# A change to a kernel

A Trainium2 kernel in raw Bass. Each change is traced through the code before it is run; then its result is given, and at the end why.

## The inputs

From the reference program:

~~~python
D_MODEL = 1024
BATCH = 1
SEQ = 512
DEPTH = 2
N_A = DEPTH // 2
N_B = DEPTH - N_A
RET_HEADS = 4
RET_QK_DIM = D_MODEL // RET_HEADS
RET_V_DIM = 2 * RET_QK_DIM
RET_V_TOTAL = RET_HEADS * RET_V_DIM
RET_CHUNK = 128
A_IN_WIDTH = 2 * D_MODEL + 2 * RET_V_TOTAL
SWA_HEAD_DIM = 64
SWA_Q_HEADS = D_MODEL // SWA_HEAD_DIM
SWA_KV_HEADS = SWA_Q_HEADS // 8
SWA_GROUP = SWA_Q_HEADS // SWA_KV_HEADS
SWA_Q_WIDTH = SWA_Q_HEADS * SWA_HEAD_DIM
KV_WIDTH = SWA_KV_HEADS * SWA_HEAD_DIM
WINDOW = 128
BLOCK = 128
REL_BUCKETS = 32
REL_MAX_DIST = 128
EPS = 1e-6
DEPTH_2 = 1
D_MIX = D_MODEL
MLA_HEADS = 4
MLA_NOPE = 128
MLA_ROPE = 64
MLA_QK = MLA_NOPE + MLA_ROPE
MLA_V = 128
MLA_Q_LORA = 384
MLA_KV_LORA = 256
DIFF_HEADS = 4
DIFF_DQK = 64
DIFF_DV = 2 * DIFF_DQK
IN_MLA = MLA_Q_LORA + MLA_KV_LORA + MLA_ROPE
IN_DIFF_Q = DIFF_HEADS * 2 * DIFF_DQK
IN_DIFF_V = DIFF_HEADS * DIFF_DV
IN_COLS = IN_MLA + 2 * IN_DIFF_Q + IN_DIFF_V
ROPE_THETA = 10000.0
Q_BLOCK = 128
RMS_EPS = 1e-6
def setup_inputs(seed=0):
    out = dict(first_inputs(seed))
    for name, value in second_inputs(seed + 1).items():
        if name != "x":
            out[name + "_2"] = value
    return out
def setup_inputs(seed=0):
    import zlib
    import numpy as np
    out = dict(_drawn_inputs(seed))
    spreads = {}
    factors = {'kv_norm_g': 8.0,
     'k_norm_g': 8.0,
     'b_norm_g': 8.0,
     'b_q_norm_g': 8.0,
     'b_sinks': 6.701,
     'ada_b_2': 4.533,
     'norm1_g_2': 8.0,
     'mla_q_lat_g_2': 22.472,
     'mla_w_q_up_2': 5.953,
     'mla_kv_lat_g_2': 24.598,
     'mla_w_kv_up_2': 3.583,
     'mla_q_g_2': 25.12,
     'mla_k_g_2': 8.0,
     'diff_q_g_2': 64.0,
     'diff_k_g_2': 64.0,
     'diff_lq1_2': 64.0,
     'diff_lk1_2': 64.0,
     'diff_lq2_2': 200.0,
     'diff_lk2_2': 8.0,
     'diff_subln_g_2': 200.0,
     'norm2_g_2': 8.0,
     'peer_w_q_2': 3.006,
     'peer_sub_keys_2': 3.026,
     'peer_u_2': 3.343,
     'peer_v_2': 3.0}
    for name, (base, spread) in spreads.items():
        noise = np.random.default_rng([zlib.crc32(name.encode()), seed]).standard_normal(out[name].shape)
        drawn = base * np.exp(spread * noise) if base else spread * noise
        out[name] = __import__('jax').numpy.asarray(drawn.astype(out[name].dtype))
    for name, factor in factors.items():
        out[name] = (out[name] * factor).astype(out[name].dtype)
    return out
~~~

## The kernel

This version passes the check below. Parts that the changes do not touch are left out, as marked.

~~~python
from collections import namedtuple
from contextlib import ExitStack
import numpy as np
import concourse.bass as bass
from concourse import mybir
F32 = mybir.dt.float32
U32 = mybir.dt.uint32
F32R = mybir.dt.float32r
F16 = mybir.dt.float16
ALU = mybir.AluOpType
ACT = mybir.ActivationFunctionType
AX = mybir.AxisListType
P = 128
T = 512
NT = T // P
D = 1024
KD = D // P
NB = 8
BANK = 512
# ... lines 20 to 32 left out
PEER_H, NKEYS, TOPK = 8, 128, 16
# ... lines 34 to 36 left out
GATHERED = 2
DENSE = NT - GATHERED
DT = DENSE * P
PAIR = 2
STEPS = NKEYS // PAIR
REGIONS = 4
RKEYS = NKEYS // REGIONS
RSTEPS = STEPS // REGIONS
# ... lines 45 to 48 left out
NE = DENSE
HEAD_STEPS = STEPS // PEER_H
# ... lines 51 to 62 left out
PIECE = 1024
NPIECE = 4
NEXPERTS = 8
# ... lines 66 to 135 left out
    for half in range(2):
# ... lines 137 to 166 left out
        for half in range(2) if v >= SWA_OUT and v % 2 else ():
# ... lines 168 to 171 left out
        for half in range(2) if t == 2 else ():
# ... lines 173 to 259 left out
    for n, what, at, heads, width in ((0, "ql", 0, 1, Q_LAT), (1, "kvl", 0, 1, KV_LAT), (1, "kpe", KV_LAT, 1, ROPE),
                                      (2, "dq", 0, 8, ROPE), (3, "dk", 0, 8, ROPE)):
# ... lines 262 to 267 left out
def network(nc, ins, out):
# ... lines 269 to 313 left out
    with ExitStack() as ctx:
# ... lines 315 to 318 left out
        def sem(name):
            return ctx.enter_context(nc.semaphore(name))
        xres = sb("xres", [P, NT, D])
        ring = sb("ring", [P, 3 * NPIECE * PIECE])
# ... lines 323 to 369 left out
        w_hi = [parts(f"w_hi{q}", "ring", (NPIECE + 2 * q) * PIECE, PIECE) for q in range(NPIECE)]
        w_lo = [parts(f"w_lo{q}", "ring", (NPIECE + 2 * q + 1) * PIECE, PIECE) for q in range(NPIECE)]
        x_hi = parts("x_hi", "hT", 0, KD, T)
        x_lo = {"a": parts("x_lo_a", "xres", 0, KD, T), "b": parts("x_lo_b", "work", 4096, KD, T),
# ... lines 374 to 381 left out
        gates = tables[:, 0:2048].rearrange("p (a d) -> p a d", a=2)
# ... lines 383 to 385 left out
        a_x, a_sq = W(8192, NT, D), W(20480, NT, D)
# ... lines 387 to 389 left out
        b_kvT, b_qT, b_xn, b_qn = W(0, KD, T), W(0, KD, T), W(16384, NT, D), W(8192, NT, D)
# ... lines 391 to 396 left out
        c_xn = W(0, NT, D)
# ... lines 398 to 414 left out
        d_xn, d_qT = W(4096, NT, D), W(23552, 4, DT)
        d_s = [W(5120 + g * DT, DENSE, NKEYS) for g in range(PEER_H)] + \
              [W(2048 + g * DT, DENSE, NKEYS) for g in range(PEER_H)]
# ... lines 418 to 427 left out
        late_s = xres[:, :, :].rearrange("p t (f u n) -> p (t f) u n", u=GATHERED, n=NKEYS)
        keys = W(20480, 2 * PEER_H, NKEYS)
        kept = [hT[:, k, 0:GATHERED * P] for k in range(KD)]
        iT, jT = xres[:, 0, 0:P].bitcast(F16), xres[:, 0, P:2 * P].bitcast(F16)
        gT = [xres[:, 0, 2 * P:3 * P].bitcast(F16), xres[:, 0, 3 * P:4 * P].bitcast(F16)]
        by_slot = lambda v: v[:, 0:GATHERED * SLOTS].rearrange("p (h u k) -> p h u k", u=GATHERED, k=TOPK)
        eidx = by_slot(consts[:, NKEYS:NKEYS + GATHERED * SLOTS].bitcast(U32))
        g_late = by_slot(consts[:, NKEYS + GATHERED * SLOTS:NKEYS + 2 * GATHERED * SLOTS])
        r_a, r_coef = by_slot(kept[5]), by_slot(kept[6])
        e_sum = kept[7][:, 0:GATHERED * PEER_H].rearrange("p (h u) -> p h u", u=GATHERED)
        e_inv = kept[7][:, 16:16 + GATHERED * PEER_H].rearrange("p (h u) -> p h u", u=GATHERED)
        r_y = [tables[:, 0:D], hT[:, 0:4, 0:GATHERED * P]]
        LateRanking = namedtuple("LateRanking", "rank eq sums sel")
        def late_places(place):
            def Y(at, *dims):
                n = int(np.prod(dims))
                v = place[:, at:at + n]
                return v.rearrange("p (a b) -> p a b", b=dims[-1]) if len(dims) == 2 else \
                    v.rearrange("p (a b c) -> p a b c", b=dims[1], c=dims[2]) if len(dims) == 3 else v
            n, k = GATHERED, GATHERED * TOPK
            return LateRanking(
                rank=Ranking(
                    scr=Y(0, 2 * n, NKEYS), cand=Y(512, n, SUMS), cscr=Y(784, n, SUMS), eq=None,
                    v=Y(1056, 2, n, TOPK), idxf=Y(1120, 2, n, TOPK), idx=Y(1184, 2, n, TOPK).bitcast(U32),
                    pos=Y(1248, 3, k).bitcast(U32), posf=Y(1344, 2, k), past=Y(1408, k)),
                eq=[Y(0, k, TOPK), Y(512, k, TOPK)], sums=Y(1440, n, TOPK), sel=Y(1472, 2, n, TOPK))
        late = [late_places(W(14336, 2048))] + [late_places(ring[:, 10240:12288])] * (PEER_H - 1)
        d_h2 = tables[:, 2048:4096].rearrange("p (t d) -> p t d", d=D)
        grid = W(0, RSTEPS, RSTEPS, PAIR * BATCH).rearrange("p x y (j t) -> p x y j t", t=BATCH)
        u_ring, v_ring = W(16384, 2, PAIR, KD, P), W(20480, 2, PAIR, D)
        twins = lambda v: v.bitcast(F16).rearrange("p (g n t) -> p g n t", g=BATCH // TWIN, t=TWIN)
        i_cols = consts[:, NKEYS + 2 * GATHERED * SLOTS:NKEYS + 2 * GATHERED * SLOTS + DT]
        wide_iota = consts[:, 0:NKEYS * TWIN // 2].bitcast(F16).rearrange("p (i t) -> p i t", t=TWIN)
        hot_i = [twins(ring[:, 8192 + b * 1024:8192 + (b + 1) * 1024]) for b in range(2)]
        hot_j = [[twins(v) for v in vs] for vs in ((ysum[:, 0:256], ysum[:, 256:512]), (spare[:, 0:256], spare[:, 256:512]))]
        g_rest = spare[:, 0:DT]
        experts = [W(8192 + r * 2 * D, 2 * D) for r in range(4)] + \
                  [ring[:, r * 2 * D:(r + 1) * 2 * D] for r in range(4)] + [ring[:, 8192:10240]]
        def row_place(slot):
            return slot if slot <= NEXPERTS else (slot - 1) % NEXPERTS
        def landings(slot):
            return 1 if slot <= NEXPERTS else (slot - 1) // NEXPERTS + 1
        def place_user_before(slot):
            return slot - (NEXPERTS + 1 if slot <= 2 * NEXPERTS else NEXPERTS)
        first_places = [experts[6], ring[:, 10240:12288]]
        first_u = [v.rearrange("p (j k i) -> p j k i", j=PAIR, k=KD) for v in first_places]
        u_slots = [u_ring[:, s] for s in range(2)]
        act_hot = [twins(v) for v in (experts[7][:, 0:D], experts[7][:, D:2 * D], experts[7][:, 0:D])]
# ... lines 476 to 481 stand in the diff
        piece_loaded = [sem(f"piece_loaded{s}") for s in range(NPIECE)]
        w_high = sem("w_high")
        w_split = sem("w_split")
        w_used = sem("w_used")
        x_high = sem("x_high")
        kvT_even = sem("kvT_even")
        kvT_odd = sem("kvT_odd")
        o_high = sem("o_high")
        x_low = sem("x_low")
        x_again = sem("x_again")
        x_loaded = [sem(f"x_loaded{t}") for t in range(NT)]
        const_loaded = sem("const_loaded")
        ret_loaded = sem("ret_loaded")
        row_loaded = sem("row_loaded")
        gate_bias = sem("gate_bias")
        bias_kept = sem("bias_kept")
        bias_loaded = sem("bias_loaded")
        made = sem("made")
        sq_done = sem("sq_done")
        ms_done = sem("ms_done")
        rr_done = sem("rr_done")
        xn_done = sem("xn_done")
        silu_c = sem("silu_c")
        ada_step = sem("ada_step")
        mod_done = sem("mod_done")
        qk_tmp = sem("qk_tmp")
        qk_done = sem("qk_done")
        z_sq = sem("z_sq")
        z_ms = sem("z_ms")
        z_p = sem("z_p")
        z_r = sem("z_r")
        bias_done = sem("bias_done")
        k_sq = sem("k_sq")
        k_ss = sem("k_ss")
        k_ms = sem("k_ms")
        k_r = sem("k_r")
        k_n = sem("k_n")
        hn_sq = sem("hn_sq")
        hn_ss = sem("hn_ss")
        hn_ms = sem("hn_ms")
        hn_r = sem("hn_r")
        kvl_scaled = sem("kvl_scaled")
        sw_s = sem("sw_s")
        sw_m = sem("sw_m")
        sw_d = sem("sw_d")
        sinks_done = sem("sinks_done")
        sw_e = sem("sw_e")
# ... lines 529 to 539 left out
        at_p = sem("at_p")
        at_rl = sem("at_rl")
        at_w = sem("at_w")
        od_sq = sem("od_sq")
        od_ms = sem("od_ms")
        od_r = sem("od_r")
        od_rr = sem("od_rr")
        od_scaled = sem("od_scaled")
        sub_done = sem("sub_done")
        out_tmp = sem("out_tmp")
        last_gate = sem("last_gate")
        route = sem("route")
        route_e = sem("route_e")
        routed = sem("routed")
        placed = sem("placed")
        pick_step = sem("pick_step")
        picked = sem("picked")
        keys_loaded = sem("keys_loaded")
        x_kept = sem("x_kept")
        late_step = sem("late_step")
        late_placed = sem("late_placed")
        late_exp = sem("late_exp")
        iota_ready = sem("iota_ready")
        gate_part = sem("gate_part")
        u_loaded = [sem(f"u_loaded{b}") for b in range(2)]
        first_u_loaded = [sem(f"first_u_loaded{n}") for n in range(2)]
        v_loaded = [sem(f"v_loaded{b}") for b in range(2)]
        hot_step = sem("hot_step")
        rows_weighted = sem("rows_weighted")
        weights_made = sem("weights_made")
        rows_summed = sem("rows_summed")
        hot_ready = sem("hot_ready")
        spread_summed = sem("spread_summed")
        one_made = sem("one_made")
        i_kept = sem("i_kept")
        squared = sem("squared")
        hot_act = sem("hot_act")
        last_sum = sem("last_sum")
        spread_kept = sem("spread_kept")
        u_done = sem("u_done")
        dense_gelu = sem("dense_gelu")
        dense_coef = sem("dense_coef")
        v_done = sem("v_done")
        g_loaded = [sem(f"g_loaded{r}") for r in range(NEXPERTS + 1)]
        g_used = sem("g_used")
        dotted = sem("dotted")
        gelu_done = sem("gelu_done")
# ... lines 587 to 592 stand in the diff
            eng.wait_ge(bank_full[b], use + 1)
            return ps[:, b, :]
        def taken(ins_, *key):
            ins_.then_inc(bank_free[jobs(*key)[0]], 1)
        def drained(eng, *key):
            b, use = jobs(*key)
            eng.wait_ge(bank_free[b], use + 1)
        def raw(*name):
            c = place[name]
            n = pieces[c].src.shape[1]
            at = c % NPIECE * PIECE
            return ring[:, at:at + n].rearrange("p (k c) -> p k c", k=pieces[c].kt)
        def arrived(eng, *name):
            c = place[name]
            eng.wait_ge(piece_loaded[c % NPIECE], 16 * (c // NPIECE + 1))
        def high_low(*name):
            q = split_at[name]
            n = splits[q].src.shape[1]
            return [v[q % NPIECE][:, 0:n].rearrange("p (k c) -> p k c", k=splits[q].kt) for v in (w_hi, w_lo)]
        def used(eng, piece):
            if piece.last is None:
                eng.wait_ge(w_used, counted[piece.name])
            else:
                full(eng, *piece.last)
        def sqbuf(n):
            return tmp[:, n % 2, :]
        block = ctx.enter_context(nc.Block())
        @block.sync
        def _(sp):
            def load_piece(c):
                at = c % NPIECE * PIECE
                sp.dma_start(ring[:, at:at + pieces[c].src.shape[1]], pieces[c].src).then_inc(piece_loaded[c % NPIECE], 16)
            load_piece(0)
            sp.dma_start(ident[:], ins["ident"]).then_inc(const_loaded, 16)
            for t in range(NT):
                sp.dma_start(a_x[:, t, :], ins["x"][t * P:(t + 1) * P, :]).then_inc(x_loaded[t], 16)
                if t == 0:
                    sp.dma_start(cols[:], ins["cols"]).then_inc(const_loaded, 16)
            for c, piece in enumerate(pieces):
                name = piece.name
                if c == 0:
                    continue
                if name == ("a_in", 1, 0):
                    sp.dma_start(trigA, ins["trig_a"]).then_inc(ret_loaded, 16)
                    sp.dma_start(decay, ins["decay"]).then_inc(ret_loaded, 16)
                if c >= NPIECE:
                    before = pieces[c - NPIECE]
                    if before.kind == "ada":
                        sp.wait_ge(ada_step, KD * before.name[1] + 2 * before.name[2] + 2)
                    elif before.kind == "split":
                        sp.wait_ge(w_split, split_at[before.name] + 1)
                    else:
                        full(sp, *before.last)
                load_piece(c)
                if name == ("pq", 0, 0):
                    full(sp, "mT", KD - 1)
                    sp.dma_start(keys[:], ins["sub_keys"].rearrange("p (a n) -> p a n", n=NKEYS)).then_inc(keys_loaded, 16)
                if name == ("a_out", 1, 0):
                    drained(sp, "ret_s", RET_H - 1, NT - 1)
                    sp.dma_start(gates, ins["gate_b"]).then_inc(gate_bias, 16)
                    full(sp, "a_in", 11, 3)
                    for t in range(NT):
                        sp.dma_start(xres[:, t, :], ins["x"][t * P:(t + 1) * P, :]).then_inc(x_again, 16)
            u_rows = ins["u_steps"].rearrange("n p c -> p n c")
            v_rows = ins["peer_v"].rearrange("(i n) d -> i n d", i=NKEYS)
            def load_u(n, b):
                sp.dma_start(u_ring[:, b, :, :, :].rearrange("p j k i -> p (j k i)").unsqueeze(1),
                             u_rows[:, bass.ds(n, 1), :]).then_inc(u_loaded[b], 16)
            def load_v(n, b):
                sp.dma_start(v_ring[:, b, :, :], v_rows[:, bass.ds(n * PAIR, PAIR), :]).then_inc(v_loaded[b], 16)
            for n in range(2):
                sp.dma_start(first_places[n].unsqueeze(1), u_rows[:, n:n + 1, :]).then_inc(first_u_loaded[n], 16)
            for n in range(2):
                load_u(n + 2, n)
            full(sp, "peer_l", 2 * PEER_H - 1)
            sp.wait_ge(picked, 2 * PEER_H - 1)
            sp.wait_ge(routed, 2)
            for n in range(2):
                load_v(n, n)
            with sp.Fori(1, STEPS // 2 - 1) as turn:
                for b in range(2):
                    n = turn * 2 + b
                    sp.wait_ge(v_done, n - 1)
                    load_v(n, b)
                    sp.wait_ge(u_done, n + 1)
                    load_u(n + 2, b)
# ... lines 679 to 686 stand in the diff
        def _(pe):
            opened = [0]
            def start(*key):
                assert jobs.number[key] == opened[0], key
                opened[0] += 1
                b, use = jobs(*key)
                if use:
                    pe.wait_ge(bank_free[b], use)
                return ps[:, b, :]
            def end(mm, *key):
                mm.then_inc(bank_full[jobs(*key)[0]], 1)
            def transposes(key, src, ready=None):
                o = start(*key)
                for t in range(NT):
                    s = src(t)
                    if ready is not None:
                        ready(t)
                    mm = pe.transpose(o[0:s.shape[1], t * P:(t + 1) * P], s, ident[:])
                end(mm, *key)
            def stream_transposes(name, xn, ready):
                def one(k, t):
                    mm = pe.transpose(ps[:, jobs(name, k)[0], t * P:(t + 1) * P], xn[:, t, k * P:(k + 1) * P], ident[:])
                    if t == NT - 1:
                        end(mm, name, k)
                for k in range(KD):
                    start(name, k)
                    for t in range(NT - 1):
                        if k == 0:
                            ready(t)
                        one(k, t)
                ready(NT - 1)
                for k in range(KD):
                    one(k, NT - 1)
            def project(keys_, names, x, tokens, width, tile_major=0, ready=[lambda k: None] * 2, order=range(4),
                        ahead=lambda i: None):
                os = {}
                steps, k = [], 0
                for name in names:
                    steps.append((name, range(k, k + splits[split_at[name]].kt)))
                    k += len(steps[-1][1])
                major = len(steps) - tile_major
                def one(i, name, ks):
                    whi, wlo = high_low(*name)
                    if name == names[0]:
                        os[i] = start(*keys_[i])
                    for a, columns in ((0, (0, 1)), (1, (0,))):
                        for k in ks:
                            if i == 0:
# ... lines 735 to 845 left out
            def swa_scores(v, i):
# ... lines 847 to 853 left out
                for m in range(2):
                    for half in range(2):
                        rows_ = slice(half * SWA_D, (half + 1) * SWA_D)
# ... lines 857 to 941 left out
            for n in range(n_units + ATT_LAG):
                if n < n_units:
                    kind, h, i = att_units[n]
                    q, N = slice(i * P, (i + 1) * P), (i + 1) * P
# ... lines 946 to 954 left out
                    else:
# ... lines 956 to 958 left out
                        for c in range(2):
                            rows_ = slice(c * ROPE, (c + 1) * ROPE)
# ... lines 961 to 970 left out
                for what, hh in TURNED.get(n, ()):
                    at = slice(hh * P, (hh + 1) * P)
# ... lines 973 to 1035 left out
            def key_scores(queries, name, g, buf):
                drained(pe, queries, g)
                o = start(name, g)
                for t in range(DENSE):
# ... lines 1040 to 1042 left out
            ALL, EARLY, LATE = range(KD), slice(GATHERED * P, T), slice(0, GATHERED * P)
# ... lines 1044 to 1063 left out
            def table(i, src):
                o = start("pairs", i)
                for t in range(DENSE):
# ... lines 1067 to 1069 left out
            pe.sem_inc(spread_summed, 2)
# ... lines 1071 to 1079 left out
            def spread_gates(m, s, hot):
# ... lines 1081 to 1086 left out
                mm.then_inc(spread_summed, 1)
# ... lines 1088 to 1095 left out
            def last_dense_v(n, s, load):
                pe.wait_ge(v_loaded[s], load)
                pe.wait_ge(dense_coef, n + 1)
                for t in range(DENSE):
# ... lines 1100 to 1106 left out
            def dense_v(n, s, load, first=False):
                pe.wait_ge(v_loaded[s], load)
                pe.wait_ge(dense_coef, n + 1)
                for j in range(PAIR):
                    for t in range(DENSE):
# ... lines 1112 to 1163 left out
            dense_v(STEPS - 2, STEPS % 2, STEPS // 2 * 16)
            last_dense_v(STEPS - 1, 1 - STEPS % 2, STEPS // 2 * 16)
            def sum_rows(u, weight, row, halves, first=False, last=False):
                for half in halves:
                    at = slice(half * BANK, (half + 1) * BANK)
# ... lines 1169 to 1172 left out
            for u in range(GATHERED):
                pe.wait_ge(g_used, (STEPS - 1) * STEP_ROWS - 2 * GATHERED + u + 1)
# ... lines 1175 to 1180 left out
                for halves in ((0, 1),) if u == 0 else ((0,), (1,)):
                    pe.wait_ge(weights_made, u + 1)
                    sum_rows(u, row_weight[0][u], row_v[0][row_place((STEPS - 1) * STEP_ROWS - GATHERED + u)], halves)
                    pe.wait_ge(weights_made, GATHERED + u + 1)
                    sum_rows(u, row_weight[2][u], row_v[0][row_place((STEPS - 1) * STEP_ROWS + u)], halves, last=True)
        @block.vector
        def _(dve):
            def stream_norm(n, xn, t, turn=None):
                dve.wait_ge(rr_done, NT * n + (t if turn is None else turn) + 1)
                dve.tensor_scalar(xn[:, t, :], xres[:, t, :], stat[:, 2, t:t + 1], None, ALU.mult).then_inc(xn_done, 1)
# ... lines 1191 to 1195 left out
            def add_residual(name, n, xn, gate=None, between=None, ahead_of_last=None):
                for half in range(2):
                    if half == 1 and between is not None:
                        between()
                    for t in range(NT):
# ... lines 1201 to 1205 left out
                        x = xres[:, t, half * BANK:(half + 1) * BANK]
# ... lines 1207 to 1232 left out
            def ada_out(n):
                part, half = ADA_ORDER[n] // 2, ADA_ORDER[n] % 2
                o = full(dve, "ada", n)
                if part in (2, 5):
                    g = gates[:, part // 3, half * BANK:(half + 1) * BANK]
# ... lines 1238 to 1400 left out
            def swa_limits(v):
                g = v % SWA_KV
                m_, d_ = swa_stat(0, v), swa_stat(1, v)
                at = slice(2 * SWA_JOBS * g, 2 * SWA_JOBS * (g + 1))
# ... lines 1405 to 1435 left out
            def swa_low(q, half):
                dve.wait_ge(o_high, RET_K + 2 * q + half + 1)
                at = slice(4 * half, 4 * half + 4), slice(q * P, (q + 1) * P)
# ... lines 1439 to 1557 left out
            def att_norm(n):
                kind, h, i = att_units[n]
                N = (i + 1) * P
                at = slice(n % 16, n % 16 + 1)
# ... lines 1562 to 1581 left out
            def att_out(n):
                kind, h, i = att_units[n]
                at = slice(n % 16, n % 16 + 1)
# ... lines 1585 to 1589 left out
            def att_scale(n):
                kind, h, i = att_units[n]
                at = slice(i * DIFF_H, (i + 1) * DIFF_H)
# ... lines 1593 to 1626 left out
            def add_last(half, t, i):
                o = full(dve, "c_out", half, t)
                x = xres[:, t, half * BANK:(half + 1) * BANK]
                dve.tensor_tensor(tmp[:, i % 2, :], o, gates[:, 0, half * BANK:(half + 1) * BANK],
# ... lines 1631 to 1841 left out
            def one_hot_j(region, m):
                dve.wait_ge(spread_summed, m + 1)
                dve.tensor_tensor(hot_j[m % 2][1], batch_of(jT, m, RKEYS), numbers(region * RKEYS, RKEYS),
                                  ALU.is_equal).then_inc(hot_step, 1)
            def one_hot_i(m):
                dve.tensor_tensor(hot_i[m % 2], batch_of(iT, m, NKEYS), numbers(0, NKEYS), ALU.is_equal)
            def weighted_j(m):
                dve.wait_ge(hot_step, m + 1)
                for part in range(PARTS):
                    last = dve.tensor_tensor(hot_j[m % 2][part], hot_j[m % 2][1], batch_of(gT[part], m, RKEYS), ALU.mult)
                last.then_inc(hot_ready, 1)
            coef_steps = Steps(coef_step)
            def dot_rows(n, pair, tiles=range(GATHERED)):
                h, k = n // HEAD_STEPS, n % HEAD_STEPS * STEP_K + pair
                for u in tiles:
                    slot = n * STEP_ROWS + pair * GATHERED + u
                    e = row_place(slot)
                    dve.wait_ge(g_loaded[e], 16 * landings(slot))
                    dve.tensor_tensor_reduce(out=experts[e][:, 0:D], in0=experts[e][:, 0:D], in1=d_h2[:, u, :],
                                             scale=1.0, scalar=0.0, op0=ALU.mult, op1=ALU.add,
                                             accum_out=r_a[:, h, u, k:k + 1]).then_inc(dotted, 1)
            def row_coefs(n, pairs=(0, STEP_K)):
                h, at = n // HEAD_STEPS, slice(n % HEAD_STEPS * STEP_K + pairs[0], n % HEAD_STEPS * STEP_K + pairs[1])
                if n % HEAD_STEPS == 0 and pairs[0] == 0:
                    dve.wait_ge(late_exp, GATHERED * (h + 1))
                    coef_steps(dve.reciprocal(e_inv[:, h, :], e_sum[:, h, :]))
                    coef_steps.settle()
                    coef_steps(dve.tensor_tensor(g_late[:, h], g_late[:, h],
                                                 e_inv[:, h, :].unsqueeze(2).to_broadcast([P, GATHERED, TOPK]), ALU.mult))
                    coef_steps.settle()
                dve.wait_ge(gelu_done, n + 1 + (n > 0 or pairs[0] > 0) + (n == STEPS - 1 and pairs[0] > 0))
                coef_steps(dve.tensor_tensor(r_coef[:, h, :, at], r_coef[:, h, :, at], g_late[:, h, :, at], ALU.mult))
            def add_rows(n, pair, tiles=range(GATHERED)):
                h, k = n // HEAD_STEPS, n % HEAD_STEPS * STEP_K + pair
                for u in tiles:
                    slot = n * STEP_ROWS + pair * GATHERED + u
                    if slot >= GATHERED:
                        dve.wait_ge(g_used, slot + 1 - GATHERED)
                    dve.scalar_tensor_tensor(r_y[u], row_v[u][row_place(slot)], r_coef[:, h, u, k:k + 1], r_y[u],
                                             ALU.mult, ALU.add).then_inc(g_used, 1)
            def last_sums(u, halves):
                slot = STEPS * STEP_ROWS - GATHERED + u
                for half in halves:
                    dve.wait_ge(rows_summed, 1 if u == 0 else 2 + half)
                    at = slice(half * BANK, (half + 1) * BANK)
                    dve.scalar_tensor_tensor(xres[:, u, at], row_v[0][row_place(slot)][:, at],
                                             r_coef[:, PEER_H - 1, u, TOPK - 1:TOPK], row_ps[u][:, half, :],
                                             ALU.mult, ALU.add).then_inc(last_sum, 1)
            def gathered_out(u, halves):
# ... lines 1891 to 1897 stand in the diff
                dve.tensor_tensor(xres[:, GATHERED + t, :], y, gates[:, 1, :], ALU.mult).then_inc(out_ready, 1)
            def gating(n):
                region = n // RSTEPS
                if n % RSTEPS == 0:
                    dve.wait_ge(spread_kept, (region + 1) * RSTEPS + 2)
                dve.wait_ge(dense_gelu, n + 1)
                gated = tmp[:, n % 2, :].rearrange("p (j b t) -> p j b t", b=RSTEPS, t=BATCH)
                gate = grid[:, n % RSTEPS] if region % 2 == 0 else grid[:, :, n % RSTEPS]
                dve.tensor_tensor(gated, gated, gate.rearrange("p b j t -> p j b t"), ALU.mult).then_inc(dense_coef, 1)
            for m in range(RSTEPS):
                one_hot_j(0, m)
                if m not in ACT_HOT:
                    one_hot_i(m)
                weighted_j(m)
                if m < 4:
                    late_piece(0, 4 + m)
            for i in range(GATHERED * 2):
                drained(dve, "h2", i)
            full(dve, "pqL", 2 * PEER_H - 1)
            dot_rows(0, 0, (0,))
            gating(0)
            dot_rows(0, 0, (1,))
            dve.wait_ge(y_zero, GATHERED)
            row_coefs(0, (0, 1))
            coef_steps.settle()
            add_rows(0, 0)
            dot_rows(0, 1)
            for n in range(STEPS - 1):
                region = n // RSTEPS
                batches = SPREAD_LATER[n] if n < len(SPREAD_LATER) else (n + RSTEPS,)
                if region + 1 < REGIONS:
                    for m in batches[0:1]:
                        one_hot_j(region + 1, m)
                        if m in DVE_HOT:
                            one_hot_i(m)
                elif n < STEPS - 2:
                    gating(n + 1)
                row_coefs(n, (0, STEP_K) if n else (1, 2))
                if region + 1 < REGIONS:
                    for m in batches[0:1]:
                        weighted_j(m)
                    for m in batches[1:2]:
                        one_hot_j(region + 1, m)
                        weighted_j(m)
                coef_steps.settle()
                if n == STEPS - 2:
                    dve.sem_inc(rows_weighted, 1)
                add_rows(n, 0 if n else 1)
                if n == STEPS - 3:
                    gating(STEPS - 1)
                elif n == STEPS - 2:
                    dense_out(0)
                dot_rows(n + 1, 0)
                if n == 0:
                    dve.wait_ge(u_done, 2)
                if n < len(FIRST_PIECES):
                    for piece in FIRST_PIECES[n]:
                        late_piece(1, piece)
                elif (n + 2) // HEAD_STEPS + 1 < PEER_H:
                    for piece in NEXT_PIECES[(n + 2) % HEAD_STEPS]:
                        late_piece((n + 2) // HEAD_STEPS + 1, piece)
                if region + 1 < REGIONS:
                    gating(n + 1)
                if 0 < n < STEPS - 2:
                    add_rows(n, 1)
                if n == STEPS - 2:
                    dense_out(1)
# ... lines 1965 to 1970 stand in the diff
        @block.scalar
        def _(act):
            split_n = [0]
            def high_parts(end):
                while split_n[0] < min(end, len(splits)):
                    q = split_n[0]
                    piece = splits[q]
                    if q >= NPIECE:
                        used(act, splits[q - NPIECE])
                    arrived(act, *piece.name)
                    n = piece.src.shape[1]
                    at = place[piece.name] % NPIECE * PIECE
                    act.activation(w_hi[q % NPIECE][:, 0:n], ring[:, at:at + n], ACT.Copy).then_inc(w_high, 1)
                    split_n[0] += 1
            def high_parts_for(*name):
                high_parts(split_at[name] + NPIECE)
            def stream_squares(n, xn, ready, tiles=range(NT)):
                for t in tiles:
                    ready(t)
                    act.activation(xn[:, t, :], xres[:, t, :], ACT.Square,
                                   accum_out=stat[:, 0, t:t + 1]).then_inc(sq_done, 1)
            act.wait_ge(const_loaded, 32)
            high_parts(1)
            for k in range(KD):
                o = full(act, "xT_a", k)
                act.activation(x_hi[:, k, :], o, ACT.Copy, scale=col("a_g", k)).then_inc(x_high, 1)
                if k % 2:
                    high_parts(min(k // 2 + 2, NPIECE))
            act.dma_start(bias_w, ins["rel_bias"]).then_inc(row_loaded, 16)
            act.dma_start(bias_hot, ins["bias_hot"]).then_inc(row_loaded, 16)
            act.dma_start(bias_mask, ins["bias_mask"]).then_inc(row_loaded, 16)
            act.dma_start(rows[:], ins["rows"]).then_inc(row_loaded, 16)
            act.dma_start(iota[:], ins["iota"]).then_inc(row_loaded, 16)
            act.dma_start(causal, ins["causal"]).then_inc(row_loaded, 16)
            act.dma_start(trig[:], ins["trig"]).then_inc(row_loaded, 16)
            for t in range(NT):
                act.wait_ge(x_loaded[t], 16)
                act.activation(a_sq[:, t, :], a_x[:, t, :], ACT.Square, accum_out=stat[:, 0, t:t + 1]).then_inc(sq_done, 1)
            act.activation(csil[:], col("c", 0, KD), ACT.Silu).then_inc(silu_c, 1)
            for n in range(12):
                high_parts_for("a_in", n, 3)
                if n == 9:
                    drained(act, "bias", 0)
                    act.dma_start(ins["bias_rows"].rearrange("p h u -> h p u"),
                                  bias_mask.unsqueeze(1).to_broadcast([SWA_H, P, 384])).then_inc(bias_kept, 16)
                if n == RET_H:
                    act.wait_ge(rr_done, NT)
                if n == 11:
# ... lines 2019 to 2106 left out
            def gated_high(q):
                for half in range(2):
                    act.wait_ge(sw_u, 2 * q + half + 1)
                    at = slice(4 * half, 4 * half + 4), slice(q * P, (q + 1) * P)
# ... lines 2111 to 2173 left out
            for n in range(n_units + ATT_LAG):
                if n < n_units:
                    kind, h, i = att_units[n]
                    N = (i + 1) * P
                    for c in range(1 if kind == "m" else 2):
# ... lines 2179 to 2182 left out
                        at = slice(n % 16, n % 16 + 1)
# ... lines 2184 to 2235 left out
            for t in range(NT):
                act.dma_start(out[t * P:(t + 1) * P, :], xres[:, t, :]).then_inc(x_kept, 16)
# ... lines 2238 to 2264 left out
            act.wait_ge(x_kept, 16 * NT)
# ... lines 2266 to 2272 left out
            def keep_gates(region, m):
                s, b = m % 2, m % RSTEPS
                dst = grid[:, :, b] if region % 2 == 0 else grid[:, b]
                act.wait_ge(spread_summed, m + 3)
# ... lines 2277 to 2328 left out
            def hot_tile(m):
                act.wait_ge(spread_summed, m + 1)
                if m == RSTEPS + 1:
                    act.wait_ge(g_used, NEXPERTS + 1)
                square_i(m, hot_i[m % 2])
                hot_from_squares(hot_i[m % 2])
            def row_gelu(n, pairs=(0, STEP_K)):
                h, s = n // HEAD_STEPS, n % HEAD_STEPS
                at = slice(s * STEP_K + pairs[0], s * STEP_K + pairs[1])
# ... lines 2338 to 2342 left out
            for n in range(STEPS):
                if 1 <= n < STEPS - RSTEPS:
                    gelu(n + 1)
                for m in TILES_AT[n] if n < len(TILES_AT) else (n + 1 + RSTEPS,):
                    if m < STEPS:
                        hot_tile(m)
                if n + RSTEPS < STEPS:
# ... lines 2350 to 2354 left out
                if n + 1 < STEPS:
                    if (n + 1) % HEAD_STEPS == 0:
                        late_exps((n + 1) // HEAD_STEPS)
                    if STEPS - RSTEPS < n + 2 < STEPS:
                        gelu(n + 2)
                    if n + 1 < STEPS - 1:
# ... lines 2361 to 2368 left out
            row_gelu(STEPS - 1, (0, 1))
            act.wait_ge(last_gate, GATHERED)
            act.wait_ge(gelu_done, STEPS + 1)
# ... lines 2372 to 2374 left out
            row_gelu(STEPS - 1, (1, 2))
        @block.gpsimd
        def _(pool):
# ... lines 2378 to 2389 left out
            def stream_rsqrt(n, order=range(NT)):
                for i, t in enumerate(order):
# ... lines 2392 to 2394 left out
                    at = slice(t, t + 1)
                    rsqrt(stat[:, 0, at], stat[:, 1, at], r_tok[:, at] if n == 0 else stat[:, 2, at], 1, D,
# ... lines 2397 to 2407 left out
            def low_parts(end):
                while split_n[0] < min(end, len(splits)):
# ... lines 2410 to 2414 left out
                    pool.tensor_tensor(w_lo[q % NPIECE][:, 0:n], ring[:, at:at + n], w_hi[q % NPIECE][:, 0:n],
# ... lines 2416 to 2453 left out
            for u in range(DIFF_H * NT):
# ... lines 2455 to 2458 left out
                at = slice(i * DIFF_H + h, i * DIFF_H + h + 1)
# ... lines 2460 to 2466 left out
                pool.tensor_tensor(rstat[:, 2, at], rstat[:, 1, at], minus_half[:, 0:1], ALU.pow).then_inc(od_r, 1)
            low_parts(len(splits))
            stream_rsqrt(3, LAST_ORDER)
            steps_done = 0
            for h in range(PEER_H):
                halves = range(2) if h + 1 < PEER_H else range(1)
                eq = [v.rearrange("p (t k) a -> p t k a", k=TOPK) for v in pick_eq[h % 2]]
                pool.wait_ge(placed, h + 1)
                for a in halves:
                    numbers = early[h % 2].idxf[:, a].unsqueeze(2).to_broadcast([P, NE, TOPK, TOPK])
                    pool.tensor_tensor(eq[a], eq[a], numbers, ALU.mult).then_inc(pick_step, 1)
                width = TOPK // 2
                while width:
                    steps_done += len(halves)
                    pool.wait_ge(pick_step, steps_done)
                    for a in halves:
                        if width > 1:
                            pool.tensor_tensor(eq[a][:, :, :, 0:width], eq[a][:, :, :, 0:width],
                                               eq[a][:, :, :, width:2 * width], ALU.add).then_inc(pick_step, 1)
                        else:
                            pool.tensor_tensor(r_sel[:, a, :, h, :], eq[a][:, :, :, 0], eq[a][:, :, :, 1],
                                               ALU.add).then_inc(picked, 1)
                    width //= 2
            pool.memset(astat[:, 0, 0:1], 1.0).then_inc(one_made, 1)
            pool.memset(r_y[0], 0.0).then_inc(y_zero, 1)
            for h in range(PEER_H):
                pool.wait_ge(late_placed, h + 1)
                for i in range(HEAD_STEPS * STEP_ROWS):
                    slot = h * HEAD_STEPS * STEP_ROWS + i
                    k, u = divmod(i, GATHERED)
                    if slot == NEXPERTS - 2:
                        pool.wait_ge(u_done, 1)
                    if slot == NEXPERTS - 1:
                        pool.wait_ge(spread_summed, ACT_HOT[-1] + 3)
                    if slot == NEXPERTS // 2:
                        full(pool, "pqL", 2 * PEER_H - 1)
                        pool.memset(r_y[1], 0.0).then_inc(y_zero, 1)
                    if slot == NEXPERTS:
                        pool.wait_ge(spread_summed, RSTEPS + 2)
                    if slot > NEXPERTS:
                        pool.wait_ge(g_used, place_user_before(slot) + 1)
                    pool.indirect_dma_start(
                        experts[row_place(slot)], None, ins["peer_uv"],
                        bass.IndirectOffsetOnAxis(ap=eidx[:, h, u, k:k + 1], axis=0)
                    ).then_inc(g_loaded[row_place(slot)], 16)
            pool.wait_ge(x_kept, 16 * NT)
            for i in range(DENSE):
# ... lines 2514 to 2523 stand in the diff
        w.reshape(k // P, P, n // width, width).transpose(2, 1, 0, 3)).reshape(n // width, P, (k // P) * width)
def _colvec(v):
    return np.ascontiguousarray(v.reshape(-1, P).T)
def shape_constants():
    f = np.float32
    c = {"ident": np.eye(P, dtype=f)}
    half = np.arange(P, dtype=f)
    lin = (half / f(P - 1)).astype(f)
    angle = (f(1.0) / np.power(f(10000.0), lin, dtype=f)).astype(f)
    arg = (np.arange(T, dtype=f)[None, :] * angle[:, None]).astype(f)
    c["trig_a"] = np.stack([np.cos(arg), np.sin(arg)], 1).astype(f)
    log_gamma = np.log((1.0 - 2.0 ** (-5.0 - np.arange(RET_H))).astype(f)).astype(f)
    diff = np.arange(T)[None, :] - np.arange(P)[:, None]
    dec = np.exp(np.maximum(diff, 0).astype(f)[:, None, :] * log_gamma[None, :, None]).astype(f)
    c["decay"] = (np.where(diff[:, None, :] >= 0, dec, 0) / 16).astype(f)
    col = np.arange(896)[None, :] - 384
    c["causal"] = np.where(col <= np.arange(P)[:, None], 0.0, NEG).astype(f)
    inv = (f(1.0) / np.power(f(10000.0), (np.arange(HALF, dtype=f) / f(HALF)), dtype=f)).astype(f)
    ang = (np.arange(T, dtype=f)[:, None] * inv[None, :]).astype(f).reshape(NT, P, HALF).transpose(1, 0, 2)
    c["trig"] = np.stack([np.cos(ang), np.sin(ang)], 1).astype(f)
    dist = 255 - np.arange(384)
    inside = (dist >= 0) & (dist < P)
    d = np.clip(dist, 0, P - 1)
    large = 16 + (np.log(np.maximum(d, 1).astype(f) / f(16)) / f(np.log(8.0)) * f(16)).astype(np.int32)
    bucket = np.where(d < 16, d, np.minimum(large, 31))
    c["bias_hot"] = ((np.arange(32)[:, None] == bucket[None, :]) & inside[None, :]).astype(f)
    c["bias_mask"] = np.broadcast_to(np.where(inside, 0.0, NEG).astype(f), (SWA_H, 384)).copy()
    return c
def lay_out(i):
    a = shape_constants()
    a["x"] = np.ascontiguousarray(i["x"].reshape(T, D))
    w = i["a_w_in"][0]
    qk = np.stack([w[:, :D].reshape(D, RET_H, P, 2), w[:, D:2 * D].reshape(D, RET_H, P, 2)], 2)
    qk = qk.transpose(0, 1, 2, 4, 3).reshape(D, 2 * D)
    a["a_w_in"] = _chunks(np.concatenate([qk, w[:, 2 * D:]], 1), BANK)
    wo = i["a_w_out"][0].reshape(2, KD, P, 2, BANK).transpose(3, 0, 2, 1, 4)
    a["a_w_out"] = np.ascontiguousarray(wo).reshape(4, P, KD * BANK)
    a["w_kv"] = _chunks(i["w_kv"], 256)[0]
    wb = i["b_w_in"][0]
    order = [4 * (t // 2) + 2 * half + t % 2 for t in range(8) for half in range(2)]
    q = wb[:, :D].reshape(D, SWA_H, SWA_D)[:, order, :].reshape(D, D)
    pairs = [SWA_H // SWA_KV * g + h for h in range(SWA_H // SWA_KV) for g in range(SWA_KV)]
    gate = wb[:, D:].reshape(D, SWA_H, SWA_D)[:, pairs, :].reshape(D, D)
    a["b_w_in"] = _chunks(np.concatenate([q, gate], 1), BANK)
    a["b_w_out"] = _chunks(i["b_w_out"][0].reshape(SWA_H, SWA_D, D)[pairs].reshape(D, D), BANK)
    a["rel_bias"] = np.ascontiguousarray(i["rel_bias"])
    wc = i["w_in_2"][0]
# ... lines 2571 to 2583 left out
    u = i["peer_u_2"][0].reshape(NKEYS, STEPS, PAIR, KD, P)
    a["u_steps"] = np.ascontiguousarray(u.transpose(1, 4, 2, 3, 0)).reshape(STEPS, P, PAIR * D)
# ... lines 2586 to 2598 left out
    ab = i["ada_b_2"].reshape(6, D)
    a["gate_b"] = every(np.concatenate([ab[2], ab[5]]))
    return {k: np.ascontiguousarray(v) for k, v in a.items()}
def build(nc, arrays):
    ins = {n: nc.dram_tensor(f"in_{n}", v.shape, F32, kind="ExternalInput").ap() for n, v in arrays.items()}
    ins["bias_rows"] = nc.dram_tensor("bias_rows", [P, SWA_H, 384], F32, kind="Internal").ap()
    out = nc.dram_tensor("out", [T, D], F32, kind="ExternalOutput").ap()
    network(nc, ins, out)
def kernel(**inputs):
# ... lines 2608 to 2614 left out
    return r.results[0]["out"].reshape(1, T, D)
~~~

## The check

Each version is built for the chip and then run in the instruction-level simulator with its race detector on. The run must end, and the outputs must be finite and agree with the reference within bounds. A version can fail by a data race, a semaphore race, a deadlock, NaN or inf, wrong values, a read of memory that it has not written, or a refusal by the build. The simulator fills memory that was never written with NaN and refuses most reads of bytes that still belong to an earlier tile.

## Change 1, to the kernel above

~~~diff
--- before.py
+++ after.py
@@ -476,6 +476,7 @@
         quarters = lambda v: v.rearrange("p (a b) -> p a b", b=GATHERED * P)
         row_weight = [[u_ring[:, 0, 0, i * GATHERED + u, :] for u in range(GATHERED)] for i in range(3)]
         row_ps = [ps[:, 6:8, :], ps[:, 4:6, :]]
+        kept_x = [ring[:, 8192 + u * D:8192 + (u + 1) * D] for u in range(GATHERED)]
         row_v = [[v[:, D:2 * D] for v in experts], [quarters(v[:, D:2 * D]) for v in experts]]
         bank_full = [sem(f"bank_full{b}") for b in range(NB)]
         bank_free = [sem(f"bank_free{b}") for b in range(NB)]
@@ -587,6 +588,9 @@
         coef_step = sem("coef_step")
         y_zero = sem("y_zero")
         out_ready = sem("out_ready")
+        kept_loaded = sem("kept_loaded")
+        rows_stored = sem("rows_stored")
+        half_gated = sem("half_gated")
         stored = sem("stored")
         def full(eng, *key):
             b, use = jobs(*key)
@@ -679,8 +683,19 @@
             for n in range(STEPS - 2, STEPS):
                 sp.wait_ge(v_done, n - 1)
                 load_v(n, n % 2)
+                if n == STEPS - 2:
+                    sp.wait_ge(x_kept, 16 * NT)
+                    sp.wait_ge(spread_summed, STEPS + 2)
+                    sp.wait_ge(g_used, NEXPERTS + 1)
+                    for u in range(GATHERED):
+                        sp.dma_start(kept_x[u], out[u * P:(u + 1) * P, :]).then_inc(kept_loaded, 16)
             sp.wait_ge(x_kept, 16 * NT)
-            sp.wait_ge(stored, 16 * (DENSE + 2 * GATHERED))
+            for i in range(2 * GATHERED):
+                t, at = i // 2, slice(i % 2 * BANK, (i % 2 + 1) * BANK)
+                sp.wait_ge(out_ready, DENSE + i + 1)
+                sp.dma_start(out[t * P:(t + 1) * P, at], xres[:, t, at]).then_inc(rows_stored, 16)
+            sp.wait_ge(rows_stored, 16 * 2 * GATHERED)
+            sp.wait_ge(stored, 16 * DENSE)
             sp.wait_ge(row_loaded, 16 * 7)
             sp.wait_ge(gate_bias, 16)
         @block.tensor
@@ -1891,7 +1906,9 @@
                 for half in halves:
                     at = slice(half * BANK, (half + 1) * BANK)
                     dve.wait_ge(last_sum, 2 * u + half + 1)
-                    dve.tensor_tensor(xres[:, u, at], xres[:, u, at], gates[:, 1, at], ALU.mult).then_inc(out_ready, 1)
+                    dve.tensor_tensor(xres[:, u, at], xres[:, u, at], gates[:, 1, at], ALU.mult).then_inc(half_gated, 1)
+                    dve.wait_ge(half_gated, 2 * u + half + 1)
+                    dve.tensor_tensor(xres[:, u, at], xres[:, u, at], kept_x[u][:, at], ALU.add).then_inc(out_ready, 1)
             def dense_out(t):
                 dve.wait_ge(v_done, STEPS + t)
                 y = ps[:, 2 * t:2 * t + 2, :].rearrange("p b d -> p (b d)")
@@ -1965,6 +1982,7 @@
                 dot_rows(n + 1, 1)
             row_coefs(STEPS - 1, (1, 2))
             coef_steps.settle()
+            dve.wait_ge(kept_loaded, 16 * GATHERED)
             for u, halves in ((0, (0, 1)), (1, (0,)), (1, (1,))):
                 last_sums(u, halves)
                 gathered_out(u, halves)
@@ -2514,10 +2532,6 @@
                 t = GATHERED + i
                 pool.wait_ge(out_ready, i + 1)
                 pool.dma_start(out[t * P:(t + 1) * P, :], xres[:, t, :], accum_op=ALU.add).then_inc(stored, 16)
-            for i in range(2 * GATHERED):
-                t, at = i // 2, slice(i % 2 * BANK, (i % 2 + 1) * BANK)
-                pool.wait_ge(out_ready, DENSE + i + 1)
-                pool.dma_start(out[t * P:(t + 1) * P, at], xres[:, t, at], accum_op=ALU.add).then_inc(stored, 16)
 def _chunks(w, width):
     k, n = w.shape
     return np.ascontiguousarray(
~~~

### Trace

1. The diff, in order.
- `kept_x` is a new name for `ring[:, 8192:9216]` and `ring[:, 9216:10240]`.
- Three semaphores are new: `kept_loaded`, `rows_stored`, `half_gated`.
- SP, at n = 62 of its last two trips, takes three waits and issues two loads from `out` into `kept_x`. Its tail gains four plain stores of row tiles 0 and 1, a wait on `rows_stored`, and a smaller wait on `stored`.
- DVE's `gathered_out` multiplies, waits, then adds `kept_x`.
- DVE waits on `kept_loaded` before the last sums.
- Pool loses its four accumulating half-row DMAs.

2. Who else owns `ring[:, 8192:10240]`? `ring` has 3·4·1024 = 12288 columns, so the range is inside it. `hot_i` takes 8192+b·1024, both buffers, and `experts[8]` is `ring[:, 8192:10240]`. `experts[4..7]` end at 8192. `first_places[1]` and the later `late_places` start at 10240. The splits `w_hi`/`w_lo` also cover the range, but the hot tiles already reuse their space. The live contenders are therefore `hot_i` and `experts[8]`.

3. Can a hot tile still be read or written when the load lands? SP waits `spread_summed >= STEPS + 2` = 66. PE adds 2 at once, then `mm.then_inc(spread_summed, 1)` per batch. With REGIONS·RSTEPS = 64 batches, m = 63 brings the value to 66. ACT's `keep_gates` waits for m + 3, which for m = 63 is the same 66, so the value is reached and marks the last batch. The increment sits on a matmul; the Trainium skill's PSUM page states that engine-attached updates fire on completion, and its tensor page that matmuls complete in program order. At 66 every PE read of `hot_i` is over.

4. The writers of `hot_i`: DVE's `one_hot_i(m)` precedes `weighted_j(m)`, whose last instruction increments `hot_ready`. ACT's `hot_tile(m)` is guarded by `m < STEPS`, and DVE's batches stop where `region + 1 < REGIONS` fails, at n = 48, whose last batch was 47 + 16 = 63. No batch 64 exists. PE's waits before its reads are left out, but a hot tile has to be made before its matmul. Nothing printed writes `hot_i` after batch 63.

5. `experts[8]`: `row_place(8)` = 8, while `row_place(9)` = 8 % 8 = 0, and 255 maps to 254 % 8 = 6. The place is used once, by slot 8. `add_rows` increments `g_used` per slot in order, slot 8 bringing it to 9, and SP waits `NEXPERTS + 1` = 9. The gather was awaited through `g_loaded[8]`, and the dot precedes its coefficient. The place is free.

6. Does SP's new block stall anything? Order on SP: Fori ends with n = 61; then `wait v_done 61`, `load_v(62)`, the three waits, two loads, `wait v_done 62`, `load_v(63)`. Batch 63 is prepared by DVE at trip 47 and by ACT at about the same trip, needing dense values long before 62. `g_used` 9 falls around trip 2. `x_kept` 64 comes from ACT's four stores, which ACT itself awaits before its later work. None needs `load_v(63)`. DVE's `dense_out(0)` waits `v_done` 64, which needs `load_v(63)`, but it comes after everything SP asks for. No cycle forms.

7. What do the loads read? `out` rows 0 to 255, written by ACT's `out[t * P:(t + 1) * P, :], xres[:, t, :]`. The wait `x_kept >= 64` is the full total of four DMAs, so the warning about two DMAs sharing a semaphore does not bite: only the full sum passes. Likewise `kept_loaded` 32 is the whole of two loads, and it has no other wait. Shapes are [128, 1024] on both sides. No cast appears, as `out` is F32 and the DMA is issued from SP as a plain copy.

8. DVE at the end. After `coef_steps.settle()`, `wait kept_loaded 32`, then (u 0; halves 0, 1), (1; 0), (1; 1). Values: `last_sum` 1, 2, 3, 4; `half_gated` waits 2u+half+1 = 1, 2, 3, 4, each against the multiply just issued. Is the in-place read after write covered? The DRAIN alone would not be enough by the vector page; the wait on `half_gated` supplies the completion. The add takes `xres[:, u, at]` and `kept_x[u][:, at]`, both [128, 512] fp32 in SBUF starting at partition 0. It is a legal pair.

9. `out_ready`: `dense_out(0)` and `dense_out(1)` run in trip 62, before the tail, giving 1 and 2. Only the adds carry it now, giving 3, 4, 5, 6. SP waits DENSE+i+1 = 3, 4, 5, 6 with (t, half) = (0,0), (0,1), (1,0), (1,1), the order in which DVE makes them. Pool still waits for 1 and 2. One engine increments, so no wait has two possible sources.

10. Could a store to `out` overtake a load of the same rows? The store follows `out_ready >= 3`, which follows DVE's `kept_loaded` wait, so both loads are complete. ACT's earlier stores were awaited through `x_kept`. Pool's remaining accumulations touch rows 256 to 511 only. The stores touch disjoint halves, and while one reads `xres[:, 0, 0:512]` DVE writes the other half or tile 1. No overlap is left unordered.

11. Totals. `rows_stored` reaches 4·16 = 64 and SP waits 16·2·2 = 64. `stored` reaches 2·16 = 32 against `16 * DENSE` = 32. The removed Pool DMAs leave no other waiter. Three more semaphores on the printed list, roughly 140 with its arrays, stay far from 256, though left-out lines hide a few.

12. Values. Formerly the DMA added gate·sum to the kept x in DRAM; now DVE adds the same kept x in fp32 and the store overwrites. `kept_x[u]` holds rows u·128 onward, matching tile u of `xres`. Each element is x plus gated sum exactly once: the accumulating stores for tiles 0 and 1 are gone.

13. Weighing: no fault has appeared. The riskiest new access is the load into `ring[:, 8192:10240]` over the hot tiles, closed by `sp.wait_ge(spread_summed, STEPS + 2)`; the second is the overwrite of `out`, closed by `dve.wait_ge(kept_loaded, 16 * GATHERED)`. What remains uncertain is any use of this ring range in left-out lines. The forecast is a pass.

Verdict before the run: it passes the check (chance of passing: 90 in 100).

### Result

The version passed the check.

## Why change 1 passed

A near version failed with a semaphore race:

~~~text
SemaphoreRace: SP (I-554) increments semaphore 243:stored from 32 to 48 and is not ordered after Pool (I-17606)'s wait for it >= 32, which can be met by Pool (I-17590) (incremented it to 16), Pool (I-17592) (incremented it to 32) and also by Pool (I-17592) (incremented it to 32) and this update: on hardware the wait may pass after either.
~~~

From that version to this one:

~~~diff
--- before.py
+++ after.py
@@ -590,4 +590,5 @@
         out_ready = sem("out_ready")
         kept_loaded = sem("kept_loaded")
+        rows_stored = sem("rows_stored")
         half_gated = sem("half_gated")
         stored = sem("stored")
@@ -693,6 +694,7 @@
                 t, at = i // 2, slice(i % 2 * BANK, (i % 2 + 1) * BANK)
                 sp.wait_ge(out_ready, DENSE + i + 1)
-                sp.dma_start(out[t * P:(t + 1) * P, at], xres[:, t, at]).then_inc(stored, 16)
-            sp.wait_ge(stored, 16 * (DENSE + 2 * GATHERED))
+                sp.dma_start(out[t * P:(t + 1) * P, at], xres[:, t, at]).then_inc(rows_stored, 16)
+            sp.wait_ge(rows_stored, 16 * 2 * GATHERED)
+            sp.wait_ge(stored, 16 * DENSE)
             sp.wait_ge(row_loaded, 16 * 7)
             sp.wait_ge(gate_bias, 16)
~~~

The place that could most easily break is the semaphore of the output stores. The change moves four stores from Pool to SP, and Pool keeps two on `stored`. In the near version SP's `sp.dma_start(out[t * P:(t + 1) * P, at], xres[:, t, at])` ended in `.then_inc(stored, 16)`.

The message shows Pool (I-17606) waiting for `stored` >= 32. Pool (I-17590) and (I-17592) bring it to 32, but SP (I-554) raises it from 32 to 48 and is not ordered after that wait. The last wait before each of these SP stores is on `out_ready` from DVE, and none of SP's printed waits before them is on anything that follows Pool's wait or the two increments it counts. The rule comes from the message: different increments must not be able to meet one wait. Pool's wait stands in no printed line; likely it closes Pool's program.

Here SP counts on `rows_stored`: 4 × 16 = 64, met by `sp.wait_ge(rows_stored, 16 * 2 * GATHERED)`. `stored` is raised only by Pool's two DMAs, and 32 is its whole total, so both waits can be met in one way only. The passing kernel had all six stores on Pool, so one engine raised `stored`.

The new loads are ordered too: `sp.wait_ge(spread_summed, STEPS + 2)` and `sp.wait_ge(g_used, NEXPERTS + 1)` free the bytes of `kept_x`.

The trace in hindsight. The forecast was right. Steps 3, 5 and 10 close the buffer and the rows of `out`; step 11 counts `rows_stored` and `stored` without asking why they must differ.

Step 11 is likely false twice. "leave no other waiter": in the near version's message Pool (I-17606) waits for `stored` >= 32, and that wait likely remains here. "stay far from 256": the message numbers `stored` 243 in the near version, and this version adds one semaphore before it, so likely 244; if those are hardware indices, 11 higher ones remain. The build's passing settles the space.

Steps 3 and 4 rested partly on left-out lines, `TILES_AT`, `SPREAD_LATER` and PE's waits. Step 13's doubt about other users of the ring range is settled for the simulator only.

To carry over. When stores move from Pool to a second engine, check that each completion semaphore is still raised by one issuing engine.
